# A change to a kernel

A Trainium2 kernel in raw Bass. Each change is traced through the code before it is run; then its result is given, and at the end why.

## The inputs

From the reference program:

~~~python
D_MODEL = 2048
BATCH = 1
SEQ = 512
DEPTH = 1
DEC_BATCH = 8
DEC_SEQ = 4
PAST_LEN = 2048
PAGE_SIZE = 128
MIX_WIDTH = D_MODEL
NSA_HEAD_DIM = 64
NSA_HEADS = (3 * MIX_WIDTH // 4) // NSA_HEAD_DIM
NSA_KV_HEADS = 4
NSA_GROUP = NSA_HEADS // NSA_KV_HEADS
CMP_STRIDE = 16
CMP_LEN = 2 * CMP_STRIDE
SEL_LEN = 64
SEL_TOP_N = 16
NSA_WINDOW = 512
DIL_HEAD_DIM = 128
DIL_CONFIGS = ((128, 1), (512, 4), (2048, 16))
DIL_GROUPS = len(DIL_CONFIGS)
DIL_HEADS = (MIX_WIDTH // 4) // DIL_HEAD_DIM
N_ATT_HEADS = NSA_HEADS + DIL_GROUPS * DIL_HEADS
NUM_BUCKETS = 32
MAX_DISTANCE = 128
N_EXPERT_GROUPS = 4
EXPERTS_PER_GROUP = 4
N_EXPERTS = N_EXPERT_GROUPS * EXPERTS_PER_GROUP
TOP_K_EXPERT = 2
D_EXPERT = D_MODEL // 8
Q_BLOCK = 128
ALPHA = (2 * DEPTH) ** 0.25
BETA = (8 * DEPTH) ** -0.25
IN_Q_NSA = NSA_HEADS * NSA_HEAD_DIM
IN_KV_NSA = 6 * NSA_KV_HEADS * NSA_HEAD_DIM
IN_GATE = NSA_HEADS * 3
IN_DIL = DIL_GROUPS * DIL_HEADS * DIL_HEAD_DIM
NEG = -1e30
TINY = 1e-30
~~~

The reference program's inputs, by name, type and shape:

~~~text
x_prompt: float32 [1, 512, 2048]
x_sample: float32 [8, 4, 2048]
cache_nsa: float32 [1, 160, 128, 4, 4, 64]
cache_nsa_win: float32 [1, 8, 512, 2, 4, 64]
cache_dil0: float32 [1, 8, 128, 2, 4, 128]
cache_dil1: float32 [1, 8, 512, 2, 4, 128]
cache_dil2: float32 [1, 8, 2048, 2, 4, 128]
page_table: int32 [8, 16]
c_prompt: float32 [1, 2048]
c_sample: float32 [8, 2048]
rel_bias: float32 [32, 36]
w_ada: float32 [1, 2048, 12288]
b_ada: float32 [1, 12288]
w_in: float32 [1, 2048, 7752]
cmp_pool: float32 [1, 2, 32, 4]
w_o: float32 [1, 2048, 2048]
ln_g: float32 [1, 2, 2048]
ln_b: float32 [1, 2, 2048]
w_router_group: float32 [1, 2048, 4]
b_router_group: float32 [1, 4]
w_router_expert: float32 [1, 2048, 16]
b_router_expert: float32 [1, 16]
w_gate_up: float32 [1, 16, 2048, 512]
w_down: float32 [1, 16, 256, 2048]
~~~

## The kernel

This version passes the check below. Parts that the changes do not touch are left out, as marked.

~~~python
import math
from contextlib import ExitStack
import numpy as np
import concourse.bass as bass
from concourse import mybir
F32 = mybir.dt.float32
U32 = mybir.dt.uint32
I32 = mybir.dt.int32
ALU = mybir.AluOpType
ACT = mybir.ActivationFunctionType
AX = mybir.AxisListType
P = 128
D = 2048
KT = D // P
SEQ = 512
DB, DS = 8, 4
NS = DB * DS
TOK = SEQ + NS
TT = [(t * P, min(P, TOK - t * P)) for t in range((TOK + P - 1) // P)]
NTT = len(TT)
PAST = 2048
PAGE = 128
N_PAGES = PAST // PAGE
HD, NH, KV, G = 64, 24, 4, 6
DHD, DH, NG = 128, 4, 3
DIL = ((128, 1), (512, 4), (2048, 16))
NBKT = 32
C_Q = 0
C_KV = NH * HD
C_GATE = C_KV + 6 * KV * HD
# ... lines 31 to 33 left out
COLS = C_DV + NG * DH * DHD
BLK = 512
# ... lines 36 to 39 left out
ADA_FIRST = 2
NGT = NE + NX
ALPHA = 2 ** 0.25
NEG = -1e30
# ... lines 44 to 46 left out
R_NSA = 1023
W_NSA = 896
R_DIL = 383
# ... lines 50 to 92 left out
    forced = np.isin(blk, (0, 31, 32)).astype(np.float32)
# ... lines 94 to 96 left out
    for g, (_, dil) in enumerate(DIL):
# ... lines 98 to 121 left out
class Prog:
    def __init__(self, nc, ins, outs):
        self.nc, self.i, self.o = nc, ins, outs
        self.ctx = ExitStack()
        self.phase = None
        self.ring = self.sb("ring", [P, 4, 8, BLK])
        self.xt = self.sb("xt", [P, KT, TOK])
        self.ident = self.sb("ident_sb", [P, P])
# ... lines 130 to 132 left out
        self.ring_used = self.sem("ring_used")
# ... lines 134 to 138 left out
        self.banks = [self.ctx.enter_context(nc.psum_tensor(f"bank{i}", [P, 512], F32)) for i in range(8)]
        self.proj = nc.dram_tensor("proj", [TOK, COLS], F32).ap()
        self.modd = nc.dram_tensor("modd", [9, 4 * D], F32).ap()
        self.mods = nc.dram_tensor("mods", [NS, 4 * D], F32).ap()
        self.od = nc.dram_tensor("od", [NG, SEQ, DH, 130], F32).ap()
# ... lines 144 to 146 left out
        self.rowd = nc.dram_tensor("rowd_d", [NG * DH, R_DIL], F32).ap()
        self.rown = nc.dram_tensor("rown_d", [NH, R_NSA + 1], F32).ap()
        self.tabd = nc.dram_tensor("tabd", [NG * DH, P * R_DIL + P], F32)
    def sb(self, name, shape, dt=F32, ctx=None):
        return (ctx or self.ctx).enter_context(self.nc.sbuf_tensor(name, shape, dt))
    def sem(self, name, ctx=None):
        sem = self.nc.alloc_semaphore(name)
        if ctx is not None:
            if self.phase is not ctx:
                self.phase, own = ctx, []
                self.own = own
                ctx.callback(self.nc.all_engine_barrier)
                ctx.callback(lambda: self.nc.clear_and_free_semaphores(own))
            self.own.append(sem)
        return sem
    def load_half(self, eng, slot, w, row0, col0, width=BLK, wait=None):
        if wait is not None:
            eng.wait_ge(self.ring_used, wait)
        src = w[row0:row0 + 8 * P, bass.ds(col0, width)].rearrange("(t p) c -> p t c", p=P)
        eng.dma_start(self.ring[:, slot, :, 0:width], src).then_inc(self.ring_full[slot], 16)
def load_ada(R, eng, w_ada, b, kp, slot, wait):
    if wait is not None:
        eng.wait_ge(R.ring_used, wait)
    src = w_ada[2 * kp * P:2 * (kp + 1) * P, bass.ds(b * D, D)].rearrange("(t p) c -> p t c", p=P)
    eng.dma_start(R.ring[:, slot, :, :].rearrange("p (t k) c -> p t (k c)", t=2), src).then_inc(R.ring_full[slot], 16)
def ada_product(pe, R, ct, bank, kp, slot):
    for t in range(2):
        for j in range(4):
# ... lines 175 to 181 stand in the diff
    mod, ct = M["mod"], M["ct"]
    with ExitStack() as ctx:
        cs = R.sb("cs", [9, D], ctx=ctx)
# ... lines 185 to 190 stand in the diff
        id_in = R.sem("id_in", ctx)
        x_in = [R.sem(f"x_in{s}", ctx) for s in range(2)]
# ... lines 193 to 197 left out
        mod_done = R.sem("mod_done", ctx)
        modT_ps = R.sem("modT_ps", ctx)
# ... lines 200 to 216 stand in the diff
            for t, (t0, n) in enumerate(TT):
                if t >= 2:
# ... lines 219 to 224 stand in the diff
                eng.dma_start(mod[32 * j:32 * j + 9, :, :], src.to_broadcast([9, 6, BLK])).then_inc(b_in, 16)
        @block.scalar
        def _(act):
            act.wait_ge(c_in, 32)
            act.activation(cs[:, :], cs[:, :], ACT.Silu).then_inc(silu_done, 1)
            for t, (t0, n) in enumerate(TT):
                for j in range(4):
                    u = 4 * t + j
                    act.wait_ge(xT_ps, u + 1)
                    act.activation(R.xt[:, 4 * j:4 * j + 4, t0:t0 + n],
                                   ps_x[u % 2][:, 0:4 * n].rearrange("p (k n) -> p k n", n=n), ACT.Copy).then_inc(xT_done, 1)
        @block.tensor
        def _(pe):
            pe.wait_ge(silu_done, 1)
            pe.wait_ge(id_in, 16)
            for k in range(KT):
                last = pe.transpose(ps_mod[0][:, 9 * k:9 * k + 9], cs[:, k * P:(k + 1) * P], R.ident[0:9, 0:9])
            last.then_inc(ct_ps, 1)
            pe.wait_ge(ct_ready, 1)
            def x_transposes(t, j):
# ... lines 245 to 248 left out
                if u >= 2:
                    pe.wait_ge(xT_done, u - 1)
# ... lines 251 to 257 stand in the diff
                    t, j = (n - 2) // 2, 2 * ((n - 2) % 2)
                    x_transposes(t, j)
                    x_transposes(t, j + 1)
            pe.wait_ge(mod_done, NB)
            pe.wait_ge(xT_done, 4 * NTT)
            for u in range(CB):
                last = pe.transpose(ps_x[u // 4][:, (u % 4) * P:(u % 4 + 1) * P], mod[:, u // 4, (u % 4) * P:(u % 4 + 1) * P], R.ident[:, :])
# ... lines 265 to 279 stand in the diff
            def cols_of(b):
                return modt[:, b * KT:(b + 1) * KT, :].rearrange("p (j c) r -> p j c r", j=4)
# ... lines 282 to 285 left out
            for k in range(KT):
                dve.tensor_scalar(R.xt[:, k, 0:SEQ], R.xt[:, k, 0:SEQ], modt[:, KT + k, 0:1], modt[:, k, 0:1],
                                  ALU.mult, ALU.add)
            for w in range(2):
                dve.tensor_copy(sc_s[:, w, :, :].rearrange("p k (b q) -> p k b q", q=DS),
                                modt[:, w * KT:(w + 1) * KT, 1:9].unsqueeze(3).to_broadcast([P, KT, DB, DS])).then_inc(sc_done, 1)
            xs = R.xt[:, :, SEQ:TOK]
# ... lines 293 to 307 left out
def phase_proj(R, M, w_ada, w_in, first, begin, beside):
    nc = R.nc
    NB = 6 - ADA_FIRST
    mod, ct = M["mod"], M["ct"]
    with ExitStack() as ctx:
# ... lines 313 to 315 left out
        mod_done = R.sem("proj_mod_done", ctx)
# ... lines 317 to 319 left out
        block = ctx.enter_context(nc.Block())
# ... lines 321 to 370 left out
        def _(act):
            def body(b, r, width):
                it = 4 * b + r
                act.wait_ge(stage_free, it + 1)
                for t, (t0, n) in enumerate(TT):
                    w_ = width
                    if t < NTT - 1:
                        act.wait_ge(done, (NTT - 1) * it + t + 1)
                    else:
                        act.wait_ge(R.ring_used, 4 * (first + it) + 2)
                        n, w_ = P, width // 4
                    act.activation(stage[0:n, r % 2, t, 0:w_], R.banks[t][0:n, 0:w_], ACT.Copy).then_inc(evac, 1)
            rounds(act, body)
        @block.vector
        def _(dve):
            with dve.Fori(0, NB) as b:
                dve.wait_ge(R.ring_used, 4 * first + 16 * b + 16)
                cols = mod[:, bass.ds(b + ADA_FIRST, 1), :].rearrange("p a c -> p (a c)")
                dve.tensor_tensor(cols, mod_bank[0][:, :], cols, ALU.add).then_inc(mod_done, 1)
        @block.gpsimd
        def _(eng):
            def body(b, r, width):
                it = 4 * b + r
                for t, (t0, n) in enumerate(TT):
                    eng.wait_ge(evac, NTT * it + t + 1 + NTT)
                    out = stored[(r % 2) * NTT + t]
                    if t == NTT - 1:
                        store_quarters(eng, R.proj, stage[:, r % 2, t, :], it, width, out)
                        break
                    eng.dma_start(R.proj[t0:t0 + n, bass.ds(it * BLK, width)], stage[0:n, r % 2, t, 0:width]).then_inc(out, 16)
# ... lines 401 to 406 left out
            rounds(eng, body)
            eng.wait_ge(mod_done, NB + 1)
# ... lines 409 to 417 stand in the diff
        ws_set = R.sem("ws_set", ctx)
        ws_ps = R.sem("ws_ps", ctx)
        tbl = R.sb("tbl", [NBKT + 1, 36], ctx=ctx)
        ohn = R.sb("ohn", [NBKT + 1, R_NSA], ctx=ctx)
        ohd = R.sb("ohd", [NBKT + 1, NG * R_DIL], ctx=ctx)
        neg_set = R.sem("neg_set", ctx)
        tbl_in = R.sem("tbl_in", ctx)
# ... lines 425 to 427 left out
        block = ctx.enter_context(nc.Block())
        B = R.banks
        @block.sync
        def _(eng):
            eng.dma_start(ohn[:, :], I["oh_nsa"]).then_inc(in_oh, 16)
            eng.dma_start(ohd[:, :], I["oh_dil"]).then_inc(in_oh, 16)
# ... lines 434 to 444 stand in the diff
            pe.wait_ge(pool_in, 48)
            for m in range(9):
                last = pe.matmul(B[5][:, 8 * m:8 * m + 8], oj[:, m * P:(m + 1) * P], pool[:, :], start=True, stop=True)
            last.then_inc(ws_ps, 1)
            pe.wait_ge(tbl_in, 16)
            pe.wait_ge(in_oh, 32)
            pe.matmul(B[0][0:NH, 0:512], tbl[:, 0:NH], ohn[:, 0:512], start=True, stop=True).then_inc(rows_ps, 1)
            pe.matmul(B[1][0:NH, 0:511], tbl[:, 0:NH], ohn[:, 512:1023], start=True, stop=True).then_inc(rows_ps, 1)
            for g in range(NG):
                pe.matmul(B[2 + g][0:DH, 0:R_DIL], tbl[:, NH + g * DH:NH + (g + 1) * DH],
                          ohd[:, g * R_DIL:(g + 1) * R_DIL], start=True, stop=True).then_inc(rows_ps, 1)
        @block.vector
        def _(dve):
            for n, (dst, src) in enumerate([(rown[:, 0:512], B[0][0:NH, 0:512]), (rown[:, 512:1023], B[1][0:NH, 0:511])]
# ... lines 459 to 464 stand in the diff
def spread_bias_rows(R, rown, rowd, eng):
    eng.dma_start(R.rown[:, 0:R_NSA], rown[:, :]).then_inc(R.tab_out, 16)
    eng.dma_start(R.rowd.rearrange("(g h) r -> h g r", g=NG), rowd[:, :, :]).then_inc(R.tab_out, 16)
def spread_dil_rows(R, eng):
    eng.wait_ge(R.tab_out, 32)
    eng.dma_start(R.tabd.ap()[:, 0:P * R_DIL].rearrange("h (p r) -> h p r", p=P),
                  R.rowd.unsqueeze(1).to_broadcast([NG * DH, P, R_DIL])).then_inc(R.tab_out, 16)
def toeplitz(table, row, r, width):
    return table.ap()[row, P - 1:P - 1 + P * (r - 1)].rearrange("(p r) -> p r", r=r - 1)[:, 0:width]
def hankel(rows, row, width):
    at = rows[row, 0:width]
    return bass.AP(at.tensor, at.offset, [[1, P], [1, width]])
def phase_nsa_prompt(R, W, w_o):
    nc, I = R.nc, R.i
    NPAIR = NH // 2
# ... lines 480 to 482 left out
    ROW = ((0, None), (3, 0), (3, 1), (2, 0), (2, 1), (1, None))
    with ExitStack() as ctx:
        ring = R.ring[:, :, :, :].rearrange("p a b c -> p (a b c)")
# ... lines 486 to 507 left out
        block = ctx.enter_context(nc.Block())
# ... lines 509 to 837 left out
    I, O = R.i, R.o
# ... lines 839 to 855 left out
    for g, (win, _) in enumerate(DIL):
        keep = min(win, SEQ)
        for kv, c0 in enumerate((C_DK, C_DV)):
# ... lines 859 to 865 left out
        block = ctx.enter_context(nc.Block())
        @block.gpsimd
        def _(eng):
            eng.wait_ge(R.copied, 16 * R.copies)
def phase_dil_prompt(R):
    nc, I = R.nc, R.i
# ... lines 872 to 886 left out
        block = ctx.enter_context(nc.Block())
# ... lines 888 to 1031 left out
def merge_weights(dve, m, lse, w, tot, ready, wait_act, chain):
# ... lines 1033 to 1042 left out
        ins = dve.tensor_tensor(w[:, g], lse[:, g], tot, ALU.subtract)
# ... lines 1044 to 1048 left out
    for g in range(NG):
        ins = dve.tensor_tensor(w[:, g], w[:, g], tot, ALU.mult)
    link(ins)
    return step[0]
def phase_dil_merge(R):
    nc = R.nc
    with ExitStack() as ctx:
# ... lines 1056 to 1061 left out
        block = ctx.enter_context(nc.Block())
        @block.sync
        def _(eng):
            for g in range(NG):
                eng.dma_start(oc[:, g, :, :].rearrange("p (i h) c -> p i (h c)", i=4),
                              R.od[g].rearrange("(i p) h c -> p i (h c)", p=P)).then_inc(s["in"], 16)
        @block.tensor
        def _(pe):
            pe.wait_ge(s["dve"], 2)
            for h in range(DH):
                for i in range(4):
                    last = pe.transpose(R.banks[h][:, i * P:(i + 1) * P], acc[:, i * DH + h, :], R.ident[:, :])
                last.then_inc(s["out"], 1)
        @block.scalar
        def _(act):
            act.wait_ge(s["in"], 48)
            act.activation(lse[:, :, :], oc[:, :, :, 129], ACT.Ln).then_inc(s["act"], 1)
            act.wait_ge(s["dve"], 1)
            act.activation(w[:, :, :], w[:, :, :], ACT.Exp).then_inc(s["act"], 1)
            for h in (1, 3):
                act.wait_ge(s["out"], h + 1)
                act.activation(R.xt[:, 12 + h, 0:SEQ], R.banks[h][:, :], ACT.Copy)
        @block.vector
        def _(dve):
            n = merge_weights(dve, oc[:, :, :, 128], lse[:, :, :], w[:, :, :], tot[:, :], s["dve"],
                              lambda k: dve.wait_ge(s["act"], k), s["chain"])
            for g in range(NG):
                ins = dve.tensor_tensor(oc[:, g, :, 0:DHD], oc[:, g, :, 0:DHD], w[:, g, :].unsqueeze(2).to_broadcast([P, 16, DHD]), ALU.mult)
            ins.then_inc(s["chain"], 1)
            dve.wait_ge(s["chain"], n + 1)
            dve.tensor_tensor(acc[:, :, :], oc[:, 0, :, 0:DHD], oc[:, 1, :, 0:DHD], ALU.add).then_inc(s["chain"], 1)
            dve.wait_ge(s["chain"], n + 2)
            dve.tensor_tensor(acc[:, :, :], acc[:, :, :], oc[:, 2, :, 0:DHD], ALU.add).then_inc(s["dve"], 1)
            for h in (0, 2):
                dve.wait_ge(s["out"], h + 1)
                dve.tensor_copy(R.xt[:, 12 + h, 0:SEQ], R.banks[h][:, :])
S_SEL, S_SNEW, S_WIN, S_WNEW, S_CMP = 0, PAST, PAST + NS, PAST + NS + 512, PAST + 2 * NS + 512
S_COLS = S_CMP + P
B_SEL, B_WIN, B_CMP, B_NEW = 0, PAST, PAST + 512, PAST + 512 + P
B_COLS = B_NEW + NS + 28
def phase_nsa_sample(R):
    nc, I = R.nc, R.i
    with ExitStack() as ctx:
        ring = R.ring[:, :, :, :].rearrange("p a b c -> p (a b c)")
        xt = R.xt[:, :, :].rearrange("p a b -> p (a b)")
        at = [0]
        def in_xt(n):
            at[0] += n
            assert at[0] <= KT * TOK
# ... lines 1111 to 1117 stand in the diff
        small = R.sb("small", [P, 512], ctx=ctx)
        kts = [in_xt(1024).rearrange("p (a c) -> p a c", a=2) for _ in range(2)]
        win = [in_xt(2048).rearrange("p (j c) -> p j c", j=4) for _ in range(2)]
        pts = [in_xt(512) for _ in range(2)]
        qbd = R.sb("qbd", [P, 2, P], ctx=ctx)
# ... lines 1123 to 1225 stand in the diff
        b0, kt_b, s_b, sm, pt_b = B[0], B[1:3], B[3:5], B[5], B[6:8]
        width = lambda k: P - 1 if CK[k] == "cmp" else 512
        PT = [("cmp", S_CMP, P - 1), ("win", S_WIN, 512), ("winn", S_WNEW, NS)] + \
             [(f"sel{c}", 512 * c, 512) for c in range(4)] + [("seln", S_SNEW, NS)]
        with nc.Block() as block:
            @block.gpsimd
            def _(eng):
                def gather(it, bb):
                    nb = 2 * it + bb
                    eng.wait_ge(s["pg_free"], nb + CR)
                    eng.tensor_copy(idx[:, bb, :], idx_all[:, bass.ds(16 * nb, 16)]).then_inc(s["idx_slot"], 1)
                    eng.wait_ge(s["idx_slot"], nb + 1)
                    eng.tensor_tensor(spare[:, 0:1], neg1, neg1, ALU.add)
                    for g in range(N_PAGES):
# ... lines 1240 to 1250 stand in the diff
                        eng.wait_ge(s["pg_free"], nb + CR)
                        eng.dma_start(win[bb].rearrange("p j c -> p (j c)"),
                                      I["cache_nsa_win"][0, bass.ds(nb, 1)].rearrange("b (p j) k h d -> p (b j k h d)", j=4)).then_inc(s[f"win_in{bb}"], 16)
            @block.tensor
            def _(pe):
                def compress(it, bb):
# ... lines 1257 to 1260 left out
                    def pooled(g, c, k, first):
                        r0, n = 32 * c, 31 if c == 3 else 32
                        w0 = 120 - 8 * g + r0
                        return pe.matmul(b0[r0:r0 + n, 64 * k:64 * k + 64], ws[:, k, w0:w0 + n], pages[bb][:, g, 64 * k:64 * k + 64],
# ... lines 1265 to 1307 left out
                def transpose_p(it, bb, x):
                    r = 8 * (2 * it + bb) + x
                    name, c0, n = PT[x]
# ... lines 1311 to 1320 left out
                def values(it, bb, x, first, end):
                    r = 8 * (2 * it + bb) + x
                    name, c0, n = PT[x]
# ... lines 1324 to 1339 left out
                def before(it, bb):
# ... lines 1341 to 1351 left out
                    pe.matmul(sm[:, 64:97], pts[0][0:P - 1, 0:P], overlap[0:P - 1, :], start=True, stop=True)
                    values(it, bb, 0, True, True).then_inc(s["small_ps"], 1)
# ... lines 1354 to 1360 stand in the diff
                    scores(it, bb, 5)
                    transpose_p(it, bb, 1)
# ... lines 1363 to 1365 left out
                    values(it, bb, 2, False, True).then_inc(s["small_ps"], 1)
                def after(it, bb):
                    nb = 2 * it + bb
                    transpose_p(it, bb, 3)
                    for x in range(3, 8):
                        if x < 7:
                            transpose_p(it, bb, x + 1)
                        if x == 3:
# ... lines 1374 to 1379 stand in the diff
                with pe.Fori(0, DB // 2 - 1) as it:
                    before(it, 0)
# ... lines 1382 to 1395 left out
                last.then_inc(s["o_out"], 1)
            def turned(b, par):
                rows = slice(64 * (b % 2), 64 * (b % 2) + 64)
                src = kt_b[0][rows, (b // 2) * P:(b // 2 + 1) * P].rearrange("p (k r) -> p k r", k=KV)[:, :, 0:24]
                src = src.rearrange("p k (g a q) -> p k g a q", a=2, q=DS)[:, :, :, par, :]
                dst = R.nsaT[64 * par:64 * par + 64, :, 4 * b:4 * b + 4].rearrange("p (k g) q -> p k g q", k=KV)
                return dst, src
            @block.scalar
            def _(act):
                def keys_evac(it, bb, k):
# ... lines 1406 to 1408 left out
                    for pr in range(2):
                        ins = act.activation(kts[k % 2][:, pr, 0:width(k)], kt_b[pr][:, 0:width(k)], ACT.Copy)
                    ins.then_inc(s["kt_ready"], 1)
                def exps(it, bb, which):
                    c0, n = ((S_CMP, P - 1), (S_WIN, 512 + NS), (S_SEL, PAST + NS))[which]
# ... lines 1414 to 1416 left out
                def p_evac(it, bb, x):
                    name, c0, n = PT[x]
# ... lines 1419 to 1425 left out
                def before(it, bb):
                    nb = 2 * it + bb
                    act.wait_ge(s["s_ps"], done(6 * nb - 1))
                    act.activation(qbd[:, :, :], qbd_all[:, bass.ds(nb, 1), :, :].rearrange("p b a r -> p (b a) r"), ACT.Copy).then_inc(s["qbd_ready"], 1)
# ... lines 1430 to 1439 left out
                    exps(it, bb, 2)
# ... lines 1441 to 1447 stand in the diff
                    after(it, 0)
# ... lines 1449 to 1457 left out
                act.wait_ge(s["o_out"], 1)
                for b in range(0, DB, 2):
                    for par in range(2):
                        dst, src = turned(b, par)
                        act.activation(dst, src, ACT.Copy)
            @block.vector
            def _(dve):
# ... lines 1465 to 1494 left out
                def before(it, bb):
# ... lines 1496 to 1509 left out
                    dve.tensor_tensor(imp2, sm[:, 128:161], forced[:, 0:33], ALU.mult).then_inc(s["small_read"], 1)
# ... lines 1511 to 1513 left out
                    dve.wait_ge(s["small_ps"], done(5 * nb + 2))
                    nbias = bias[:, bass.ds(B_NEW + 28 - 4 * nb, NS)]
                    dve.tensor_tensor(e[:, S_SNEW:S_SNEW + NS], sm[:, 0:NS], nbias, ALU.add)
                    dve.tensor_tensor(e[:, S_WNEW:S_WNEW + NS], sm[:, NS:2 * NS], nbias, ALU.add).then_inc(s["small_read"], 1)
# ... lines 1518 to 1521 left out
                    dve.tensor_tensor(sel, sel, bmask[:, 0:32].unsqueeze(2).to_broadcast([P, 32, 64]), ALU.add)
# ... lines 1523 to 1525 left out
                    dve.wait_ge(s["small_ps"], done(5 * nb + 3))
                    dve.scalar_tensor_tensor(ob, sm[:, 256:320], c, ob, ALU.mult, ALU.add).then_inc(s["small_read"], 1)
                def after(it, bb):
                    nb = 2 * it + bb
                    c = coef(it, bb, 2, 1)
                    dve.wait_ge(s["small_ps"], done(5 * nb + 4))
                    ob = o_all[:, bass.ds(nb, 1), :].rearrange("p a d -> p (a d)")
                    dve.scalar_tensor_tensor(ob, sm[:, 256:320], c, ob, ALU.mult, ALU.add).then_inc(s["small_read"], 1)
                    dve.wait_ge(s["small_read"], done(5 * nb + 4))
                    dve.sem_inc(s["pg_free"], 1)
# ... lines 1536 to 1541 stand in the diff
                        after(it, bb)
                dve.wait_ge(s["o_out"], 1)
                for b in range(1, DB, 2):
                    for par in range(2):
                        dst, src = turned(b, par)
                        dve.tensor_copy(dst, src)
def phase_dil_sample(R):
    nc, I = R.nc, R.i
# ... lines 1550 to 1553 left out
    with ExitStack() as ctx:
        xt = R.xt[:, :, :].rearrange("p a b -> p (a b)")
        sd = xt[0:NS, 0:4608].rearrange("p (x g c) -> p x g c", x=3, g=NG)
        oh = xt[0:33, 4608:4608 + NG * DS * 160].rearrange("p (g q c) -> p g q c", g=NG, q=DS)
        rows = [R.ring[:, :, :, :].rearrange("p a b c -> p (a b c)")[:, 4608 * n:4608 * n + 4608].rearrange("p (t c) -> p t c", t=9) for n in range(3)]
# ... lines 1559 to 1567 left out
        bias = R.sb("biasd", [P, NG, 160], ctx=ctx)
        bmask = R.sb("bmaskd", [P, NS], ctx=ctx)
        pick = R.sb("pickd", [P, DB, DH, DS], ctx=ctx)
        tbl = R.sb("tbld", [33, 36], ctx=ctx)
        tblq = xt[0:33, 6912:6912 + NG * DS * P].rearrange("p (g q c) -> p g q c", g=NG, q=DS)
# ... lines 1573 to 1578 left out
        B = R.banks
        block = ctx.enter_context(nc.Block())
        bank_T, bank_S, bank_O, bank_n, bank_x = B[0:2], B[2], B[4:6], B[6], B[7]
        @block.sync
        def _(eng):
            for n in range(2 * DB):
                kv, b = n // DB, n % DB
                if n >= NSLOT:
                    m = n - NSLOT
                    if m < DB:
                        eng.wait_ge(s["T_ps"], NT * (m + 1))
                    else:
                        eng.wait_ge(s["o_ps"], m - DB + 1)
                for g, (win, dil) in enumerate(DIL):
                    src = I[f"cache_dil{g}"][0, b, :, kv].rearrange("r h d -> r (h d)").rearrange("(m j) c -> m j c", j=dil)
                    t0, w = (0, 1) if g == 0 else (1 + 4 * (g - 1), 4)
                    eng.dma_start(rows[n % NSLOT][:, t0:t0 + w, :], src[:, 0:w, :]).then_inc(ld[n % NSLOT], 16)
# ... lines 1596 to 1711 left out
                    dve.tensor_copy(dst, src).then_inc(s["setup"], 1)
            dve.wait_ge(s["ps"], 1)
            dve.tensor_scalar(qT[:, :, :, :].rearrange("p g h t -> p (g h t)"), B[0][:, 0:384], DHD ** -0.5, None, ALU.mult).then_inc(s["setup"], 1)
            dve.tensor_copy(knT[:, :, :, :].rearrange("p g h t -> p (g h t)"), B[1][:, 0:384]).then_inc(s["setup"], 1)
# ... lines 1716 to 1733 left out
            dve.tensor_copy(bias[:, :, :].rearrange("p g c -> p (g c)"), B[3][:, 0:480]).then_inc(s["setup"], 1)
            dve.wait_ge(s["setup"], NG * DS + 3)
            nb = bias[:, :, P:160]
            dve.tensor_tensor(nb, nb, bmask[:, :].unsqueeze(1).to_broadcast([P, NG, NS]), ALU.add).then_inc(s["setup"], 1)
# ... lines 1738 to 1783 left out
    nc, I = R.nc, R.i
    NB = D // BLK
# ... lines 1786 to 1802 left out
        block = ctx.enter_context(nc.Block())
# ... lines 1804 to 1806 left out
        rows = {"g": 0, "sh": 1, "sc": 2}
# ... lines 1808 to 2041 left out
        def _(eng):
            begin(eng)
# ... lines 2044 to 2051 left out
    for n, src in (("lng", "ln_g"), ("lnb", "ln_b")):
# ... lines 2053 to 2057 left out
    nc, I = R.nc, R.i
    NB = D // BLK
# ... lines 2060 to 2062 left out
        ring = R.ring[:, :, :, :].rearrange("p a b c -> p (a b c)")
# ... lines 2064 to 2076 left out
        block = ctx.enter_context(nc.Block())
# ... lines 2078 to 2126 left out
        def _(pe):
            pe.wait_ge(s["s_mean"], 1)
            pe.matmul(R.banks[7][:, 0:2], avg[:, :], mv[:, 4, :], start=True, stop=True).then_inc(s["s_mean_ps"], 1)
            pe.wait_ge(s["s_var"], 1)
            pe.matmul(R.banks[7][:, 2:4], avg[:, :], spread[:, 2:4], start=True, stop=True).then_inc(s["s_var_ps"], 1)
# ... lines 2132 to 2198 left out
    nc, I = R.nc, R.i
# ... lines 2200 to 2206 left out
        before = R.sb("before_sb", [P, P], ctx=ctx)
# ... lines 2208 to 2214 left out
        oh = R.sb("rt_oh", [P, 2, NTT, 16], ctx=ctx)
# ... lines 2216 to 2223 left out
        pr, pe_, pt, pq, pc = (R.sb(f"rt_p{i}", [P, NP], ctx=ctx) for i in range(5))
# ... lines 2225 to 2229 left out
        block = ctx.enter_context(nc.Block())
        @block.sync
        def _(eng):
            eng.dma_start(wr[:, :, 0:4], I["w_router_group"][0].rearrange("(k p) c -> p k c", p=P)).then_inc(s["in"], 16)
            eng.dma_start(wr[:, :, 4:20], I["w_router_expert"][0].rearrange("(k p) c -> p k c", p=P)).then_inc(s["in"], 16)
            eng.dma_start(br[:, 0:4], I["b_router_group"].to_broadcast([P, 4])).then_inc(s["in"], 16)
            eng.dma_start(br[:, 4:20], I["b_router_expert"].to_broadcast([P, 16])).then_inc(s["in"], 16)
            eng.dma_start(first[:, :], I["first"]).then_inc(s["in"], 16)
            eng.dma_start(before[:, :], I["before"]).then_inc(s["in"], 16)
            eng.dma_start(real[:, :], I["real"]).then_inc(s["in"], 16)
            eng.dma_start(pair_no[:, :], I["pair_no"]).then_inc(s["in"], 16)
            eng.dma_start(steps[:, :], I["steps"]).then_inc(s["in"], 16)
        @block.gpsimd
        def _(eng):
            eng.memset(ones[:, :], 1.0).then_inc(s["ones"], 1)
# ... lines 2245 to 2261 left out
        def _(act):
            act.wait_ge(s["to_exp"], 1)
            act.activation(t4[:, :, :], t4[:, :, :], ACT.Exp).then_inc(s["exp"], 1)
            act.wait_ge(s["to_exp"], 2)
            act.activation(m3[:, :], m3[:, :], ACT.Exp).then_inc(s["exp"], 1)
# ... lines 2267 to 2396 left out
        block = ctx.enter_context(nc.Block())
        B = R.banks
# ... lines 2399 to 2526 left out
def build(nc, ins, outs):
    R = Prog(nc, ins, outs)
    w_in, w_o, w_gu, w_dn = ins["w_in"][0], ins["w_o"][0], ins["w_gate_up"][0], ins["w_down"][0]
# ... lines 2530 to 2535 left out
    with R.ctx:
# ... lines 2537 to 2539 left out
        def late_copies(eng):
            copy_new_rows(R, eng)
# ... lines 2542 to 2555 stand in the diff
            W = {"tab_view": lambda h: hankel(R.rown, h, W_NSA)}
            phase_nsa_prompt(R, W, w_o)
        phase_wo_norm(R, w_o, wo_at, load_gu, late_copies)
        with ExitStack() as c:
            W = {"gw": R.sb("gw", [P, 2, NTT], ctx=c), "own": R.sb("own", [P, 2, NGT], U32, ctx=c), "whose": R.sb("whose", [P, NX], I32, ctx=c)}
# ... lines 2561 to 2567 left out
def kernel(**inputs):
# ... lines 2569 to 2573 left out
    arrays, ins = {}, {}
    for name, a in {**inputs, **shape_tables()}.items():
        a = _np.ascontiguousarray(a)
        arrays[f"in_{name}"] = a
        ins[name] = nc.dram_tensor(f"in_{name}", a.shape, _mybir.dt.from_np(a.dtype), kind="ExternalInput").ap()
# ... lines 2579 to 2582 left out
~~~

## The check

Each version is built for the chip and then run in the instruction-level simulator with its race detector on. The run must end, and the outputs must be finite and agree with the reference within bounds. A version can fail by a data race, a semaphore race, a deadlock, NaN or inf, wrong values, a read of memory that it has not written, or a refusal by the build. The simulator fills memory that was never written with NaN and refuses most reads of bytes that still belong to an earlier tile. The race detector takes semaphore waits and drains, with what follows from them, as order. Queue order serves between TensorE's matmuls and transposes, except in the row-tile case below; on another engine it does not order a compute instruction's write after an earlier compute instruction's read, whatever the distance. It also counts as data races, when nothing orders them, two engines on one PSUM bank and 32-partition quadrant, reads included; two matmuls from different row tiles of one tiling mode into one bank and quadrant; and two Pool instructions in which different Q7 cores both read or both write the same 16 partitions, the cores being counted from each operand's start partition. A wait on an engine's compute instruction covers its earlier compute instructions. Most reads of SBUF or PSUM bytes last written under another tensor's name are refused, padding included.

## Change 1, to the kernel above

~~~diff
--- before.py
+++ after.py
@@ -175,7 +175,7 @@
             last = pe.matmul(bank[32 * j:32 * j + 32, :], ct[:, 2 * kp + t, :], R.ring[:, slot, 4 * t + j, :],
                              start=(kp == 0 and t == 0), stop=(kp == 7 and t == 1))
     last.then_inc(R.ring_used, 1)
-def phase_ada(R, M, w_ada, w_in):
+def phase_ada(R, M, w_ada, w_in, tblq):
     nc, I = R.nc, R.i
     NB = ADA_FIRST
     CB = 2 * KT // 4
@@ -185,6 +185,10 @@
         modt = R.sb("modt", [P, 2 * KT, 9], ctx=ctx)
         sc_s = R.sb("sc_s", [P, 2, KT, NS], ctx=ctx)
         xn = R.sb("xn", [P, 2, D], ctx=ctx)
+        ohs = R.sb("ohs", [33, 2, 4, 512], ctx=ctx)
+        oh_in = [R.sem(f"oh_in{s}", ctx) for s in range(2)]
+        bias_ps = R.sem("bias_ps", ctx)
+        bias_done = R.sem("bias_done", ctx)
         c_in = R.sem("c_in", ctx)
         ct_zero = R.sem("ct_zero", ctx)
         b_in = R.sem("b_in", ctx)
@@ -200,17 +204,21 @@
         modT_done = R.sem("modT_done", ctx)
         sc_done = R.sem("sc_done", ctx)
         block = ctx.enter_context(nc.Block())
-        ps_mod, ps_x = R.banks[0:2], R.banks[2:4]
+        ps_mod, ps_x, ps_b = R.banks[0:2], R.banks[2:4], R.banks[4:6]
+        NC = (B_COLS + 511) // 512
+        bw = [min(512, B_COLS - 512 * c) for c in range(NC)]
         @block.sync
         def _(eng):
-            for n in range(8 * NB):
-                load_ada(R, eng, w_ada, n // 8, n % 8, n % 4, n - 3 if n >= 4 else None)
+            for n in range(4, 8 * NB):
+                load_ada(R, eng, w_ada, n // 8, n % 8, n % 4, n - 3)
             for s in range(2):
                 R.load_half(eng, s, w_in, s * 8 * P, 0, wait=8 * NB - 3 + s)
             for s in range(2, 4):
                 load_ada(R, eng, w_ada, NB, s - 2, s, 8 * NB - 3 + s)
         @block.gpsimd
         def _(eng):
+            def one_hots(c):
+                eng.dma_start(ohs[:, c % 2, :, 0:bw[c]], I["oh_smp"].rearrange("p (q c) -> p q c", q=DS)[:, :, 512 * c:512 * c + bw[c]]).then_inc(oh_in[c % 2], 16)
             eng.dma_start(cs[0:1, :], I["c_prompt"]).then_inc(c_in, 16)
             eng.dma_start(cs[1:9, :], I["c_sample"]).then_inc(c_in, 16)
             eng.dma_start(R.ident[:, :], I["ident"]).then_inc(id_in, 16)
@@ -219,6 +227,14 @@
                     eng.wait_ge(xT_ps, 4 * (t - 1))
                 src = I["x_prompt"][0, t0:t0 + n, :] if t < 4 else I["x_sample"].rearrange("b q d -> (b q) d")
                 eng.dma_start(xn[0:n, t % 2, :], src).then_inc(x_in[t % 2], 16)
+                if t == 1:
+                    one_hots(0)
+                    one_hots(1)
+                if t >= 2:
+                    eng.wait_ge(bias_ps, t - 1)
+                    one_hots(t)
+            eng.wait_ge(bias_ps, NC - 2)
+            one_hots(NC - 1)
             eng.wait_ge(ct_zero, 2)
             for j in range(4):
                 src = I["b_ada"].rearrange("a (b j c) -> a j b c", b=6, j=4)[:, j]
@@ -251,7 +267,16 @@
                 for k in range(4):
                     last = pe.transpose(ps_x[u % 2][:, k * n:(k + 1) * n], xn[0:n, t % 2, (4 * j + k) * P:(4 * j + k + 1) * P], R.ident[0:n, 0:n])
                 last.then_inc(xT_ps, 1)
+            def sample_bias(c):
+                pe.wait_ge(oh_in[c % 2], 16 * (c // 2) + 16)
+                if c >= 2:
+                    pe.wait_ge(bias_done, c - 1)
+                for q in range(DS):
+                    last = pe.matmul(ps_b[c % 2][:, 0:bw[c]], tblq[:, q, :], ohs[:, c % 2, q, 0:bw[c]], start=(q == 0), stop=(q == DS - 1))
+                last.then_inc(bias_ps, 1)
             for n in range(8 * NB):
+                if 3 <= n < 3 + 2 * NC and n % 2:
+                    sample_bias((n - 3) // 2)
                 pe.wait_ge(R.ring_full[n % 4], 16 * (n // 4) + 16)
                 ada_product(pe, R, ct, ps_mod[n // 8], n % 8, n % 4)
                 if 2 <= n < 2 + 2 * NTT:
@@ -265,15 +290,22 @@
             last.then_inc(modT_ps, 1)
         @block.vector
         def _(dve):
+            def modulation(b):
+                dve.wait_ge(R.ring_used, 8 * b + 8)
+                dve.tensor_tensor(mod[:, b, :], ps_mod[b][:, :], mod[:, b, :], ALU.add).then_inc(mod_done, 1)
             dve.memset(ct[:, :, :], 0.0).then_inc(ct_zero, 1)
             dve.memset(mod[:, :, :], 0.0).then_inc(ct_zero, 1)
             dve.wait_ge(ct_ps, 1)
             dve.wait_ge(ct_zero, 2)
             dve.tensor_copy(ct[:, :, 0:9], ps_mod[0][:, 0:9 * KT].rearrange("p (k n) -> p k n", n=9)).then_inc(ct_ready, 1)
-            dve.wait_ge(b_in, 64)
-            for b in range(NB):
-                dve.wait_ge(R.ring_used, 8 * b + 8)
-                dve.tensor_tensor(mod[:, b, :], ps_mod[b][:, :], mod[:, b, :], ALU.add).then_inc(mod_done, 1)
+            for c in range(NC):
+                dve.wait_ge(bias_ps, c + 1)
+                dve.tensor_copy(R.bias_s[:, 512 * c:512 * c + bw[c]], ps_b[c % 2][:, 0:bw[c]]).then_inc(bias_done, 1)
+                if c == 2:
+                    dve.wait_ge(b_in, 64)
+                    modulation(0)
+            for b in range(1, NB):
+                modulation(b)
             dve.wait_ge(modT_ps, 1)
             def turned(b):
                 return ps_x[b][:, :].rearrange("p (c j r) -> p j c r", c=4, j=4)[:, :, :, 0:9]
@@ -409,9 +441,13 @@
             for j in range(4):
                 eng.dma_start(R.modd.rearrange("r (b j c) -> j r b c", b=4, j=4)[j], mod[32 * j:32 * j + 9, ADA_FIRST:6, :]).then_inc(modd_out, 16)
             eng.wait_ge(modd_out, 64)
-def phase_bias_rows(R, rown, rowd):
+def phase_bias_rows(R, rown, rowd, tblq, w_ada):
     nc, I = R.nc, R.i
     with ExitStack() as ctx:
+        rowid = R.sb("rowid_sb", [P, 1], ctx=ctx)
+        pt_i = R.sb("pt_i", [P, P], I32, ctx=ctx)
+        idx_in = R.sem("idx_in", ctx)
+        tblq_set = R.sem("tblq_set", ctx)
         oj = R.sb("oj", [32, 9 * P], ctx=ctx)
         pool = R.sb("pool", [32, 8], ctx=ctx)
         pool_in = R.sem("pool_in", ctx)
@@ -434,11 +470,16 @@
             eng.dma_start(oj[:, :], I["oh_pool"]).then_inc(pool_in, 16)
             for kv in range(2):
                 eng.dma_start(pool[:, 4 * kv:4 * kv + 4], I["cmp_pool"][0, kv]).then_inc(pool_in, 16)
+            eng.dma_start(rowid[:, :], I["rowid"]).then_inc(idx_in, 16)
+            eng.dma_start(pt_i[:, :], I["page_table"].rearrange("b g -> (b g)").rearrange("(a c) -> a c", a=1).to_broadcast([P, P])).then_inc(idx_in, 16)
+            for n in range(4):
+                load_ada(R, eng, w_ada, n // 8, n % 8, n, None)
         @block.gpsimd
         def _(eng):
             eng.memset(tbl[:, :], NEG).then_inc(neg_set, 1)
             eng.wait_ge(neg_set, 1)
             eng.dma_start(tbl[0:NBKT, :], I["rel_bias"]).then_inc(tbl_in, 16)
+            eng.memset(tblq[:, :, :], 0.0).then_inc(tblq_set, 1)
             eng.memset(R.ws[:, :, :], 0.0).then_inc(ws_set, 1)
         @block.tensor
         def _(pe):
@@ -459,6 +500,13 @@
                                            + [(rowd[:, g, :], B[2 + g][0:DH, 0:R_DIL]) for g in range(NG)]):
                 dve.wait_ge(rows_ps, n + 1)
                 dve.tensor_copy(dst, src).then_inc(rows_done, 1)
+            dve.wait_ge(tbl_in, 16)
+            dve.wait_ge(tblq_set, 1)
+            for q in range(DS):
+                dst = tblq[:, q, :].rearrange("p (k r) -> p k r", k=KV)[:, :, 0:24].rearrange("p k (g q) -> p k g q", q=DS)[:, :, :, q]
+                dve.tensor_copy(dst, tbl[:, 0:NH].rearrange("p (k g) -> p k g", k=KV))
+            dve.wait_ge(idx_in, 32)
+            dve.tensor_scalar(R.idx_all[:, :], pt_i[:, :], float(PAGE), rowid[:, 0:1], ALU.mult, ALU.add)
             dve.wait_ge(ws_set, 1)
             dve.wait_ge(ws_ps, 1)
             dve.tensor_copy(R.ws[:, :, 119:128], B[5][:, 0:72].rearrange("p (m k) -> p k m", k=8))
@@ -1111,7 +1159,7 @@
             return xt[:, at[0] - n:at[0]]
         odd_pages = R.sb("odd_pages", [P, 16, 1024], ctx=ctx)
         pages = [ring.rearrange("p (g c) -> p g c", g=16), odd_pages[:, :, :]]
-        bias = R.sb("bias_s", [P, B_COLS], ctx=ctx)
+        bias = R.bias_s
         qbd_all = R.sb("qbd_all", [P, DB, 2, P], ctx=ctx)
         e = R.sb("e_s", [P, S_COLS], ctx=ctx)
         ws = R.ws
@@ -1123,103 +1171,23 @@
         kcn = R.sb("kcn", [P, 512], ctx=ctx)
         o_all = R.sb("o_all", [P, DB, HD], ctx=ctx)
         skv = in_xt(1536)[0:NS].rearrange("p (a b) -> p a b", a=6)
-        gsum = R.sb("gsum", [P, P], ctx=ctx)
         knt = small[:, 0:128].rearrange("p (k a t) -> p k a t", k=2, a=2)
         gates = small[:, 128:152].rearrange("p (b c) -> p b c", c=3)
         overlap, forced = small[:, 152:185], small[:, 185:251]
         imp, imp2, m8 = small[:, 251:284], small[:, 284:317], small[:, 317:325]
         bmask = small[:, 325:358]
-        idx_all = small[:, 358:486].bitcast(U32)
-        rowid = small[:, 486:487]
+        idx_all = R.idx_all
+        gsum = small[:, 358:486]
         mxs, nms, dens, coefs = (small[:, 487 + 4 * k:491 + 4 * k] for k in range(4))
         neg1, mxn = small[:, 503:504], small[:, 504:506]
         spare = small[:, 506:507]
         idx = R.sb("idx", [P, 2, 16], U32, ctx=ctx)
-        oh = ring[0:33, 0:4 * B_COLS].rearrange("p (q c) -> p q c", q=4)
-        tail = 4 * B_COLS
-        sq = ring[0:NS, tail:tail + 1536]
-        tblq = ring[0:33, tail + 1536:tail + 2048].rearrange("p (q r) -> p q r", q=4)
-        tbl = ring[0:33, tail + 2048:tail + 2084]
-        pt_i = ring[:, tail + 3248:tail + 3376].bitcast(I32)
-        s = {n: R.sem("ns_" + n, ctx) for n in ("in", "kv_in", "gate_in", "tbl_in", "set", "ps", "setup", "setup_act", "idx_ready", "o_out",
+        sq = e[0:NS, 0:1536]
+        s = {n: R.sem("ns_" + n, ctx) for n in ("in", "gate_in", "set", "ps", "setup", "setup_act", "o_out",
              "idx_slot", "pg_free", "win_in0", "win_in1", "comp", "kc_ready", "qbd_ready", "kt_ps", "kt_ready", "s_ps", "s_read",
              "small_ps", "small_read", "nm", "exps", "pcn", "pt_ps", "pt_ready", "link", "fin")}
         pg_in = [[R.sem(f"pg_in{b}{c}", ctx) for c in range(4)] for b in range(2)]
         B = R.banks
-        with nc.Block() as block:
-            @block.sync
-            def _(eng):
-                for pr in range(2):
-                    for par in range(2):
-                        c0 = (2 * pr + par) * G * HD
-                        eng.dma_start(sq.rearrange("p (r g a d) -> p r a g d", r=2, g=G, a=2)[:, pr, par],
-                                      R.proj[SEQ:TOK, c0:c0 + G * HD].rearrange("t (g d) -> t g d", g=G)).then_inc(s["in"], 16)
-                eng.dma_start(skv.rearrange("p a b -> p (a b)"), R.proj[SEQ:TOK, C_KV:C_KV + 1536]).then_inc(s["in"], 16)
-                eng.dma_start(oh, I["oh_smp"].rearrange("p (q c) -> p q c", q=4)).then_inc(s["in"], 16)
-                eng.dma_start(gsum[:, :], I["group_sum"]).then_inc(s["in"], 16)
-                eng.dma_start(overlap, I["overlap"]).then_inc(s["in"], 16)
-                eng.dma_start(forced, I["forced"]).then_inc(s["in"], 16)
-                eng.dma_start(rowid, I["rowid"]).then_inc(s["in"], 16)
-                eng.dma_start(pt_i, I["page_table"].rearrange("b g -> (b g)").rearrange("(a c) -> a c", a=1).to_broadcast([P, P])).then_inc(s["in"], 16)
-                eng.wait_ge(s["set"], 2)
-                eng.dma_start(tbl[0:NBKT, :], I["rel_bias"]).then_inc(s["tbl_in"], 16)
-                for h in range(NH):
-                    r0 = 32 * (h // G) + 4 * (h % G)
-                    eng.dma_start(gates[r0:r0 + 4, :, :], R.proj[SEQ:TOK, C_GATE + 3 * h:C_GATE + 3 * h + 3].rearrange("(b q) c -> q b c", q=DS)).then_inc(s["gate_in"], 16)
-            @block.gpsimd
-            def _(eng):
-                eng.memset(tbl, NEG).then_inc(s["set"], 1)
-                eng.memset(small[:, 128:152], 0.0).then_inc(s["set"], 1)
-                eng.memset(tblq, 0.0).then_inc(s["set"], 1)
-                eng.memset(qbd_all[:, :, :, :], 0.0).then_inc(s["set"], 1)
-                eng.memset(neg1, -1.0).then_inc(s["set"], 1)
-            @block.scalar
-            def _(act):
-                act.wait_ge(s["gate_in"], 16 * NH)
-                act.activation(gates, gates, ACT.Sigmoid).then_inc(s["setup_act"], 1)
-            @block.tensor
-            def _(pe):
-                pe.wait_ge(s["in"], 16 * 11)
-                for pr in range(2):
-                    for g in range(G):
-                        src = sq[:, (pr * G + g) * P:(pr * G + g + 1) * P]
-                        last = pe.transpose(B[6][:, (pr * G + g) * NS:(pr * G + g + 1) * NS], src, R.ident[0:NS, 0:NS])
-                last.then_inc(s["ps"], 1)
-                for kind in range(2):
-                    for pr in range(2):
-                        last = pe.transpose(B[7][:, (2 * kind + pr) * NS:(2 * kind + pr + 1) * NS],
-                                            skv[:, 2 + 2 * kind, pr * P:(pr + 1) * P], R.ident[0:NS, 0:NS])
-                last.then_inc(s["ps"], 1)
-                pe.wait_ge(s["setup"], 4)
-                for q in range(DS):
-                    for c in range(6):
-                        w = min(512, B_COLS - 512 * c)
-                        last = pe.matmul(B[c][:, 0:w], tblq[:, q, :], oh[:, q, 512 * c:512 * c + w], start=(q == 0), stop=(q == DS - 1))
-                last.then_inc(s["ps"], 1)
-            @block.vector
-            def _(dve):
-                dve.wait_ge(s["tbl_in"], 16)
-                dve.wait_ge(s["set"], 5)
-                for q in range(DS):
-                    dst = tblq[:, q, :].rearrange("p (k r) -> p k r", k=KV)[:, :, 0:24].rearrange("p k (g q) -> p k g q", q=DS)[:, :, :, q]
-                    dve.tensor_copy(dst, tbl[:, 0:NH].rearrange("p (k g) -> p k g", k=KV)).then_inc(s["setup"], 1)
-                dve.wait_ge(s["in"], 16 * 11)
-                dve.tensor_scalar(idx_all, pt_i, float(PAGE), rowid, ALU.mult, ALU.add).then_inc(s["setup"], 1)
-                dve.wait_ge(s["ps"], 1)
-                for pr in range(2):
-                    for par in range(2):
-                        rows = slice(64 * par, 64 * par + 64)
-                        c0 = 32 * (2 * pr + par)
-                        for g in range(G):
-                            dve.tensor_scalar(qbd_all[rows, :, pr, c0 + 4 * g:c0 + 4 * g + 4],
-                                              B[6][rows, (pr * G + g) * NS:(pr * G + g + 1) * NS].rearrange("p (b q) -> p b q", q=DS),
-                                              HD ** -0.5, None, ALU.mult).then_inc(s["setup"], 1)
-                dve.wait_ge(s["ps"], 2)
-                dve.tensor_copy(small[:, 0:128], B[7][:, 0:128]).then_inc(s["setup"], 1)
-                dve.wait_ge(s["ps"], 3)
-                for c in range(6):
-                    w = min(512, B_COLS - 512 * c)
-                    dve.tensor_copy(bias[:, 512 * c:512 * c + w], B[c][:, 0:w]).then_inc(s["setup"], 1)
         CK = ("sel0", "cmp", "sel1", "sel2", "sel3", "win")
         CR = 64
         done = lambda n: n + 1 + CR
@@ -1240,11 +1208,25 @@
                         eng.indirect_dma_start(out=pages[bb][:, g, :], out_offset=None, in_=I["cache_nsa"].rearrange("l n t a h d -> (l n t) (a h d)"),
                                                in_offset=bass.IndirectOffsetOnAxis(ap=idx[:, bb, g:g + 1], axis=0)).then_inc(pg_in[bb][g // 4], 16)
                 eng.sem_inc(s["pg_free"], CR + 1)
+                eng.wait_ge(s["set"], 2)
                 with eng.Fori(0, DB // 2) as it:
                     for bb in range(2):
                         gather(it, bb)
             @block.sync
             def _(eng):
+                for pr in range(2):
+                    for par in range(2):
+                        c0 = (2 * pr + par) * G * HD
+                        eng.dma_start(sq.rearrange("p (r g a d) -> p r a g d", r=2, g=G, a=2)[:, pr, par],
+                                      R.proj[SEQ:TOK, c0:c0 + G * HD].rearrange("t (g d) -> t g d", g=G)).then_inc(s["in"], 16)
+                eng.dma_start(skv.rearrange("p a b -> p (a b)"), R.proj[SEQ:TOK, C_KV:C_KV + 1536]).then_inc(s["in"], 16)
+                eng.dma_start(gsum, I["group_sum"]).then_inc(s["in"], 16)
+                eng.dma_start(overlap, I["overlap"]).then_inc(s["in"], 16)
+                eng.dma_start(forced, I["forced"]).then_inc(s["in"], 16)
+                eng.wait_ge(s["set"], 1)
+                for h in range(NH):
+                    r0 = 32 * (h // G) + 4 * (h % G)
+                    eng.dma_start(gates[r0:r0 + 4, :, :], R.proj[SEQ:TOK, C_GATE + 3 * h:C_GATE + 3 * h + 3].rearrange("(b q) c -> q b c", q=DS)).then_inc(s["gate_in"], 16)
                 with eng.Fori(0, DB // 2) as it:
                     for bb in range(2):
                         nb = 2 * it + bb
@@ -1354,7 +1336,7 @@
                     transpose_keys(it, bb, 4)
                     scores(it, bb, 3)
                     pe.wait_ge(s["small_read"], done(5 * nb))
-                    pe.matmul(sm[:, 128:161], gsum[:, :], imp, start=True, stop=True).then_inc(s["small_ps"], 1)
+                    pe.matmul(sm[:, 128:161], gsum, imp, start=True, stop=True).then_inc(s["small_ps"], 1)
                     transpose_keys(it, bb, 5)
                     scores(it, bb, 4)
                     new_scores(it, bb)
@@ -1374,6 +1356,17 @@
                             pe.wait_ge(s["small_read"], done(5 * nb + 3))
                         last = values(it, bb, x, x == 3, x == 7)
                     last.then_inc(s["small_ps"], 1)
+                pe.wait_ge(s["in"], 16 * 8)
+                for pr in range(2):
+                    for g in range(G):
+                        src = sq[:, (pr * G + g) * P:(pr * G + g + 1) * P]
+                        last = pe.transpose(B[6][:, (pr * G + g) * NS:(pr * G + g + 1) * NS], src, R.ident[0:NS, 0:NS])
+                last.then_inc(s["ps"], 1)
+                for kind in range(2):
+                    for pr in range(2):
+                        last = pe.transpose(B[7][:, (2 * kind + pr) * NS:(2 * kind + pr + 1) * NS],
+                                            skv[:, 2 + 2 * kind, pr * P:(pr + 1) * P], R.ident[0:NS, 0:NS])
+                last.then_inc(s["ps"], 1)
                 for n in ("kc_ready", "kt_ready", "pt_ready", "exps", "qbd_ready"):
                     pe.sem_inc(s[n], CR)
                 compress(0, 0)
@@ -1441,7 +1434,10 @@
                 def after(it, bb):
                     for x in range(3, 8):
                         p_evac(it, bb, x)
+                act.wait_ge(s["gate_in"], 16 * NH)
+                act.activation(gates, gates, ACT.Sigmoid).then_inc(s["setup_act"], 1)
                 kc_evac(0, 0)
+                act.wait_ge(s["setup"], 4 * G + 1)
                 with act.Fori(0, DB // 2 - 1) as it:
                     before(it, 0)
                     kc_evac(it, 1)
@@ -1536,6 +1532,22 @@
                     dve.sem_inc(s["fin"], 1)
                 for n in ("s_read", "small_read", "nm", "pcn", "s_ps", "small_ps", "kt_ps", "pt_ps", "comp", "fin"):
                     dve.sem_inc(s[n], CR)
+                dve.memset(small[:, 128:152], 0.0).then_inc(s["set"], 1)
+                dve.memset(neg1, -1.0).then_inc(s["set"], 1)
+                dve.memset(qbd_all[:, :, :, :], 0.0)
+                dve.drain()
+                dve.wait_ge(s["ps"], 1)
+                for pr in range(2):
+                    for par in range(2):
+                        rows = slice(64 * par, 64 * par + 64)
+                        c0 = 32 * (2 * pr + par)
+                        for g in range(G):
+                            dve.tensor_scalar(qbd_all[rows, :, pr, c0 + 4 * g:c0 + 4 * g + 4],
+                                              B[6][rows, (pr * G + g) * NS:(pr * G + g + 1) * NS].rearrange("p (b q) -> p b q", q=DS),
+                                              HD ** -0.5, None, ALU.mult).then_inc(s["setup"], 1)
+                dve.wait_ge(s["ps"], 2)
+                dve.tensor_copy(small[:, 0:128], B[7][:, 0:128]).then_inc(s["setup"], 1)
+                dve.wait_ge(s["setup_act"], 1)
                 with dve.Fori(0, DB // 2) as it:
                     for bb in range(2):
                         before(it, bb)
@@ -2542,14 +2554,19 @@
             copy_old_rows(R, eng, DB - 1)
         with ExitStack() as c2:
             R.ws = R.sb("ws", [P, 8, 247], ctx=c2)
+            R.idx_all = R.sb("idx_all", [P, P], U32, ctx=c2)
+            c1 = c2.enter_context(ExitStack())
+            R.bias_s = R.sb("bias_s", [P, B_COLS], ctx=c1)
             with ExitStack() as c:
                 rown = R.sb("rown", [NH, R_NSA], ctx=c)
                 rowd = R.sb("rowd", [DH, NG, R_DIL], ctx=c)
-                phase_bias_rows(R, rown, rowd)
+                tblq = R.sb("tblq", [NBKT + 1, DS, P], ctx=c)
+                phase_bias_rows(R, rown, rowd, tblq, ins["w_ada"][0])
                 M = {"mod": R.sb("mod", [P, 6, BLK], ctx=c), "ct": R.sb("ct", [P, KT, 32], ctx=c)}
-                phase_ada(R, M, ins["w_ada"][0], w_in)
+                phase_ada(R, M, ins["w_ada"][0], w_in, tblq)
                 phase_proj(R, M, ins["w_ada"][0], w_in, proj_at, lambda eng: spread_bias_rows(R, rown, rowd, eng), beside)
             phase_nsa_sample(R)
+            c1.close()
             phase_dil_sample(R)
             phase_dil_prompt(R)
             phase_dil_merge(R)
~~~

### Trace

1. Hunks in order.
 - `phase_ada` takes `tblq`, allocates `ohs` [33,2,4,512] and adds semaphores `oh_in[0:2]`, `bias_ps`, `bias_done`. It takes banks 4 and 5 as `ps_b`.
 - Its sync loop starts at n=4. Pool streams one-hots, PE runs `sample_bias`, and DVE evacuates into `R.bias_s` around `modulation`.
 - `phase_bias_rows` adds `rowid`, `pt_i`, `idx_in`, `tblq_set`, the fill of `tblq`, `R.idx_all`, and four `load_ada` calls.
 - `phase_nsa_sample` loses its setup block. `sq` moves into `e`, `gsum` into `small`, and setup work moves into the main block on sync, PE, ACT and DVE.
 - `build` holds `idx_all` in c2, `bias_s` in c1, and `tblq` in c.

2. Chunk counts. B_NEW = 2048+512+128 = 2688 and B_COLS = 2688+32+28 = 2748, so NC = 6 and the last width is 188. NTT = 5. Pool issues chunks 0 and 1 at t=1, chunks 2, 3, 4 at t=2, 3, 4, then chunk 5. PE takes `3 <= n < 15` with n odd: n = 3, 5, 7, 9, 11, 13 give c = 0..5. All six are loaded, multiplied and copied.

3. Is an `ohs` slot overwritten early? Chunk 2 waits `bias_ps` 1, chunk 3 waits 2, chunk 4 waits 3, chunk 5 waits NC-2 = 4. Each is the completion of chunk c-2. PE waits `oh_in[c % 2]` at 16, 16, 32, 32, 48, 48. A later load on one semaphore is issued only after PE consumed the earlier one, so two increments never compete for one wait.

4. Does the new Pool order deadlock?
 - x tile 2 waits `xT_ps` 4, produced after n=3. One-hots 2 waits `bias_ps` 1, produced at the start of n=3; chunk 2 is wanted at n=7.
 - x tile 3 waits `xT_ps` 8 (n=5), then `bias_ps` 2 (n=5); tile 3 is wanted at n=8 and chunk 3 at n=9.
 - x tile 4 waits `xT_ps` 12 (n=7), then `bias_ps` 3 (n=7); wanted at n=10 and n=11.
 - Chunk 5 waits `bias_ps` 4 (n=9) and is wanted at n=13.
 Every producer stands earlier in PE's program than its consumer.

5. DVE blocks on `b_in` 64 after chunk 2. Those DMAs sit behind chunk 5, hence behind `bias_ps` 4. Chunk 3 on PE asks for `bias_done` 2, and DVE has already given 3. So n=9 proceeds and `b_in` reaches 64. `modulation(0)` wants `ring_used` 8, reached at n=7. Then chunk 3 is copied; c=5 asks for `bias_done` 4, which follows. PE's n=12 does not need DVE. No cycle. `modulation(1)` wants 16 and comes last, giving `mod_done` 2.

6. PSUM. PE rewrites bank 4 for c=2 only after `bias_done` 1, and generally after the copy of c-2. DVE's read of bank 0 in `modulation(0)` runs while PE writes bank 1. Accumulation of chunk c opens with start at q=0 in its own bank and is finished before another matmul enters it. The 33-partition operands both start at partition 0, so there is one row tile. Operands are SBUF and outputs PSUM.

7. Ring prefetch. `load_ada(..., n, None)` for n=0..3 writes four slots nobody has used; PE waits `ring_full[n]` 16 in the next phase. Loads n >= 4 wait `n - 3`, as before. `ring_full` is not among a phase's cleared semaphores, since it is owned by `Prog`. A DMA crossing the phase end is therefore still tracked by its consumer.

8. `tblq` and `idx_all`. The whole `tbl` is memset before its DMA (`neg_set`), so DVE's wait on `tbl_in` covers row 32 too. `tblq_set` orders Pool's memset of `tblq` before DVE's copies. `idx_in` 32 covers both the rowid and page-table loads. None of these DVE writes carries an increment; PE reads `tblq` after the phase-end callback `all_engine_barrier`, which follows all of them. The index arithmetic has the same operands and dtypes as the deleted line.

9. Space. In `phase_nsa_sample`, `bias_s` only moves out, `idx_all` (512 bytes) comes in and `gsum` (512 bytes) goes: net 0. The peak of `phase_ada` as visible: ring 65536, xt 34816, ident 512, bias 10992, ws 7904, idx 512, rown 4092, rowd 4596, tblq 2048, mod 12288, ct 2048, cs 8192, modt 1152, sc_s 4096, xn 16384, ohs 16384, which is 191552 against about 212800. Other `Prog` tensors are left out. The dilated phases carry 512 bytes more; small growth.

10. Sample setup loads. `in` counts 4 for sq, plus skv, gsum, overlap, forced = 8, matching `16 * 8`. DVE reads `forced` after waiting `ps`, which follows PE's wait on `in`. gsum occupies 358..485 of `small`; mxs starts at 487. No overlap.

11. `sq` lives in `e`. Can scores overwrite it before the transposes read? e is produced from score results, and those matmuls follow the transposes on PE, so any wait on `s_ps` past the primer covers them. DVE has also waited `ps` 1 and 2 by then. The bytes read were written under `e_s` itself.

12. Gates. DVE's memset raises `set` to 1, sync waits 1 before 24 DMAs, ACT waits 384 and applies Sigmoid, DVE waits `setup_act` 1. neg1 raises `set` to 2, which Pool waits for before reading it. These two increments are both DVE's, in order.

13. qbd. The memset of `qbd_all` has no increment, but `dve.drain()` stands between it and the partial writes. The loop increments `setup` 24 times and the knt copy once: 25 = `4 * G + 1`. ACT waits that before `before(0, 0)` reads `qbd_all`. `kc_evac(0, 0)` comes before that wait but takes compressed keys, not qbd.

14. Could PE reuse banks 6 and 7 (`pt_b`) or read knt before DVE is done? `transpose_p` needs probabilities, which need scores, which need ACT's qbd copy behind `setup` 25. New scores read knt after earlier scores on PE. The exact PE waits are partly left out; the data chain requires them. Bank 7 is written while DVE reads bank 6: different banks.

15. Primers. PE now adds CR to `qbd_ready` after its transposes. PE's wait at 65 follows its own 64 and still needs ACT's one. The other PE-primed semaphores gain from ACT only after `compress` or scores, which follow the primer. DVE primes its semaphores before the new memsets.

16. Pool now gathers into `ring` during setup. The old oh, tblq and sq views in ring are gone, and skv sits in its own `in_xt` range apart from `win`. The index copy reads `idx_all`, finished phases ago. Nothing in setup reads ring.

17. Weighing. No fault was met. The riskiest new access is DVE's late read of banks 6 and 7 and write of `qbd_all` inside the main block, closed by `act.wait_ge(s["setup"], 4 * G + 1)`. Next is the `b_in` wait inside the bias loop, closed by `bias_done` already at 3. What remains open is left-out lines and unseen space in the dilated phases. The forecast is a pass.

Verdict before the run: it passes the check (chance of passing: 83 in 100).

### Result

The version passed the check. It also gave the right result on a Trainium2 chip.

## Why change 1 passed

A near version deadlocked:

~~~text
DeadlockException: Deadlock detected!
simulate(): machine quiescent with 16 timeline(s) still parked — deadlock:
  core 0 I-158: parked on SemWait { wait: SyncWait { sync_type: semaphore, id: 104, ant_name: Some("ring_used"), wait_mode: sem_ge_imm, wait_value: Some(8), wait_reg: None }, receive_overhead_ns: 0 }
  core 0 I-189: parked on SemWait { wait: SyncWait { sync_type: semaphore, id: 122, ant_name: Some("xT_ps"), wait_mode: sem_ge_imm, wait_value: Some(12), wait_reg: None }, receive_overhead_ns: 8 }
[cut]
~~~

From that version to this one:

~~~diff
--- before.py
+++ after.py
@@ -229,9 +229,11 @@
                 eng.dma_start(xn[0:n, t % 2, :], src).then_inc(x_in[t % 2], 16)
                 if t == 1:
-                    for c in range(2):
-                        one_hots(c)
-            for c in range(2, NC):
-                eng.wait_ge(bias_ps, c - 1)
-                one_hots(c)
+                    one_hots(0)
+                    one_hots(1)
+                if t >= 2:
+                    eng.wait_ge(bias_ps, t - 1)
+                    one_hots(t)
+            eng.wait_ge(bias_ps, NC - 2)
+            one_hots(NC - 1)
             eng.wait_ge(ct_zero, 2)
             for j in range(4):
~~~

The easiest place to break is the single Pool queue in `phase_ada`, which feeds both x tiles and one-hot chunks to PE. PE runs `sample_bias(2)` at n=7, before that trip's product and x transposes. It needs `oh_in[0]` at 32, so chunk 2 must already be issued.

In the near version, chunks 2 to 5 stood after the whole tile loop, behind x tile 4. That tile waits `xT_ps` 12, and the count stands at 10 after n=6; the last two increments come from n=7's transposes, behind `sample_bias(2)`. So Pool waits for PE and PE for Pool.

The message fits. I-189, parked on `xT_ps` 12, is likely Pool's tile 4. I-158, parked on `ring_used` 8, is likely sync's load n=11 (`n - 3`), since only n=0 to 6 had finished and the count was 7. PE's own wait is cut from the message.

Here `if t >= 2: eng.wait_ge(bias_ps, t - 1)` with `one_hots(t)` puts chunk 2 after tile 2, which waits only `xT_ps` 4 (n=3), and `bias_ps` 1 (n=3). Tile 4's wait for 12 then follows chunks 2 and 3. Chunk 5 needs `bias_ps` 4 (n=9) and is used at n=13.

The deciding rule comes from the code: each producer must precede its consumer in the combined queue order.

The trace in hindsight. Step 4 decided it: it walked Pool's tile and chunk waits against PE's trips, and its values recount correctly (`xT_ps` 4, 8, 12 at n=3, 5, 7; chunks wanted at n=7, 9, 11, 13). Step 5 closed the matching `b_in` risk on DVE, with `bias_done` at 3 before PE asks for 2.

The byte sum of 191552 in step 9 also recounts.

Step 7 leaned on left-out lines for who owns `ring_full`, step 14 on left-out PE waits, and step 9 on unseen `Prog` tensors. The result settles those doubts for the simulator, and the chip gave the right result. Step 17 named the late `qbd_all` setup as riskiest; the near version shows the Pool order was at least as delicate.

To carry over. When a second stream of loads joins an existing queue, write out for each load the trip that releases its wait and the trip that needs its data, including loads that stand behind another stream's wait.
